# A change to a kernel

A Trainium2 kernel in raw Bass. Each change is traced through the code before it is run; then its result is given, and at the end why.

## The inputs

From the reference program:

~~~python
D_MODEL = 1024
BATCH = 1
SEQ = 512
DEPTH = 2
DEC_BATCH = 8
DEC_SEQ = 1
PAST_LEN = 2048
PAGE_SIZE = 128
MIX_WIDTH = D_MODEL
HEAD_DIM = 64
NSA_WIDTH = MIX_WIDTH // 2
NSA_HEADS = NSA_WIDTH // HEAD_DIM
NSA_KV_HEADS = 2
HEADS_PER_KV = NSA_HEADS // NSA_KV_HEADS
KV_WIDTH = NSA_KV_HEADS * HEAD_DIM
N_BRANCH = 3
CMP_STRIDE = 16
CMP_BLOCK = 2 * CMP_STRIDE
CMP_HIDDEN = HEAD_DIM
SEL_BLOCK = 64
SEL_TOPN = 16
WINDOW = 512
ROPE_THETA = 500000.0
ROPE_DIM = HEAD_DIM // 4
Q_BLOCK = 64
RWKV_WIDTH = MIX_WIDTH - NSA_WIDTH
RWKV_HEAD = 64
RWKV_HEADS = RWKV_WIDTH // RWKV_HEAD
DECAY_LORA = 64
AAA_LORA = 64
GATE_LORA = 128
NSA_PROJ = NSA_WIDTH + 6 * KV_WIDTH + N_BRANCH * NSA_HEADS
RWKV_PROJ = 3 * RWKV_WIDTH + DECAY_LORA + AAA_LORA + GATE_LORA
IN_PROJ = NSA_PROJ + RWKV_PROJ
D_FF = 2816
CONV_WIDTH = 3
NORM_EPS = 1e-6
LNX_EPS = 64e-5
NEG = -1e30
FORCED_SCORE = 1e9
kernel_name = "hybrid_nsa_rwkv7_convffn_step"
~~~

The reference program's inputs, by name, type and shape:

~~~text
x_prompt: float32 [1, 512, 1024]
x_sample: float32 [8, 1, 1024]
cache_kv: float32 [2, 160, 128, 4, 2, 64]
page_table: int32 [8, 16]
state_win: float32 [2, 8, 512, 2, 2, 64]
state_wkv: float32 [2, 8, 8, 64, 64]
state_shift: float32 [2, 8, 1792]
state_conv: float32 [2, 8, 2, 2816]
norm_mix_pre: float32 [2, 1024]
norm_mix_post: float32 [2, 1024]
norm_ffn_pre: float32 [2, 1024]
norm_ffn_post: float32 [2, 1024]
w_in: float32 [2, 1024, 3096]
w_out: float32 [2, 1024, 1024]
cmp_pe: float32 [2, 2, 32, 64]
cmp_w1: float32 [2, 2, 32, 64, 64]
cmp_w2: float32 [2, 2, 64, 64]
rwkv_mu: float32 [2, 1792]
rwkv_w0: float32 [2, 512]
rwkv_w_up: float32 [2, 64, 512]
rwkv_a0: float32 [2, 512]
rwkv_a_up: float32 [2, 64, 512]
rwkv_g_up: float32 [2, 128, 512]
rwkv_k_k: float32 [2, 512]
rwkv_k_a: float32 [2, 512]
rwkv_r_k: float32 [2, 8, 64]
rwkv_lnx_w: float32 [2, 512]
rwkv_lnx_b: float32 [2, 512]
ffn_w_up: float32 [2, 1024, 5632]
ffn_conv_w: float32 [2, 3, 2816]
ffn_conv_b: float32 [2, 2816]
ffn_w_down: float32 [2, 2816, 1024]
~~~

## The kernel

This version passes the check below. Parts that the changes do not touch are left out, as marked.

~~~python
from contextlib import ExitStack
import math
import numpy as np
# ... lines 4 to 9 stand in the diff
AX = mybir.AxisListType.X
P = 128
D_MODEL, SEQ, DEPTH, DEC, PAST, PAGE = 1024, 512, 2, 8, 2048, 128
HD, HEADS, GROUPS = 64, 8, 2
PER = HEADS // GROUPS
TOK = SEQ + DEC
HALF = TOK // 2
KB = D_MODEL // P
PAGES = PAST // PAGE
N_POOL = (DEC * PAGES) + (DEC * PAGES) // 4
STRIDE, BLOCK = 16, 32
NCP = SEQ // STRIDE - 1
# ... lines 22 to 27 left out
RJ = RW // P
RP = 3 * RJ + 2
FF = 2816
FT = FF // P
NT = 10
CH = 64
SC = 128
# ... lines 35 to 38 left out
C_IN, C_GATE = 0, NT + RP
C_OUT = C_GATE + 1
C_UP = C_OUT + KB
# ... lines 42 to 48 stand in the diff
                  ("w0", RJ), ("a0", RJ), ("k_k", RJ), ("k_a", RJ), ("r_k", RJ), ("lnw", RJ),
                  ("lnb", RJ), ("cw0", FT), ("cw1", FT), ("cw2", FT), ("cb", FT)]:
    COLS[_name] = (_n, _n + _w)
    _n += _w
NCOL = _n
# ... lines 54 to 61 stand in the diff
    _n += _w
NCONST = _n
def constants():
    c = np.zeros((P, NCONST), np.float32)
    def put(name, a):
        lo, hi = CONST[name]
        c[:a.shape[0], lo:hi] = a
    p = np.arange(P)
    s64, t64 = np.arange(CH)[:, None], np.arange(CH)[None, :]
    two = lambda a: np.concatenate([a, a], 0)
    put("ident", np.eye(P))
    put("blk", (p[:, None] // HD == p[None, :] // HD).astype(np.float32))
    put("causal", np.where(p[None, :] <= p[:, None], 0.0, NEG))
    rot = np.zeros((P, P))
    half = ROPE // 2
    for g in range(GROUPS):
        for i in range(half):
            rot[g * HD + half + i, g * HD + i] = -1.0
            rot[g * HD + i, g * HD + half + i] = 1.0
    put("rot", rot)
    put("gmask", two(np.concatenate([s64 < t64, s64 <= t64], 1).astype(np.float32)))
    inv = np.float32(THETA) ** (-np.arange(half, dtype=np.float32) / np.float32(half))
    pos = np.concatenate([np.arange(SEQ), np.full(DEC, PAST)]).astype(np.float32)
    ang = (pos[None, :] * inv.astype(np.float32)[:, None]).astype(np.float32)
    cos, sin = np.ones((P, TOK), np.float32), np.zeros((P, TOK), np.float32)
    for g in range(GROUPS):
# ... lines 88 to 95 stand in the diff
           for i in range(LEVELS)]
    put("lev", two(np.concatenate(lev, 1).astype(np.float32)))
    put("lev0t", two(lev[0].T.astype(np.float32)))
    q = np.arange(SEQ).reshape(NQ, P).T
    end = np.arange(NCP) * STRIDE + BLOCK - 1
    put("cmask", np.where(end[None, None, :] <= q[:, :, None], 0.0, NEG).reshape(P, -1))
    c0, s0 = np.arange(NCS) * STRIDE, np.arange(NSEL) * SELB
    put("hit", ((c0[:, None] < s0 + SELB) & (c0[:, None] + BLOCK > s0)).astype(np.float32))
    r = np.arange(ROWS)
    put("same", (r[:, None] // PER == r[None, :] // PER).astype(np.float32))
    put("selb", (r[:, None] // HEADS == np.arange(DEC)[None, :]).astype(np.float32))
    cur = PAST // SELB
# ... lines 108 to 114 stand in the diff
    def go(self, ins):
        self.n += 1
        ins.then_inc(self.sem, 1)
    def settle(self):
        self.eng.wait_ge(self.sem, self.n)
    def do(self, ins):
        self.go(ins)
        self.settle()
    def tell(self, sem):
        self.settle()
        self.eng.sem_inc(sem, 1)
def build(nc, I, O):
# ... lines 127 to 136 stand in the diff
        gate_s = sb("gate_s", [ROWS, 3])
        state = sb("state", [P, RJ, CH])
        rstd = sb("rstd", [P, 2, HALF])
        pages = sb("pages", [1, DEC * PAGES], I32)
# ... lines 141 to 146 stand in the diff
            if reset is not None:
                where[0] = reset
            n = int(np.prod(shape))
            a = arena[:, where[0]:where[0] + n]
            where[0] += n
            assert where[0] <= ARENA, where[0]
            if len(shape) > 1:
                names = "abcde"[:len(shape)]
                a = a.rearrange(f"p ({' '.join(names)}) -> p {' '.join(names)}",
                                **{k: s for k, s in zip(names[1:], shape[1:])})
            return a
        sq = at(KB, TOK, reset=0)
        pr = at(RP, 1 + TOK, reset=0)
        prev_s = at(RP, DEC)
        lora = at(2 * RW)
        rw0 = where[0]
        dif = at(RP, SC)
        xs = at(RP, SC)
        tanw = at(SC)
        siggl = at(SC)
        sw = at(RJ, SC)
        aa = at(RJ, SC)
        gg = at(RJ, SC)
        kk = at(RJ, SC)
        t0 = at(RJ, SC)
        t1 = at(RJ, SC)
        km = at(RJ, SC)
        cum = at(RJ, SC)
        pin = at(RJ, SC)
        pex = at(RJ, SC)
# ... lines 177 to 207 left out
        pt_s = at(PAGES, ROWS)
# ... lines 209 to 228 left out
        rr = at(2, 2)
        cm = at(3, HEADS)
        pp = at(2, 2, WIN, reset=8192)
# ... lines 232 to 237 stand in the diff
        cprev = at(FT, 2, DEC)
# ... lines 239 to 250 stand in the diff
        S = {n: ctx.enter_context(nc.semaphore(n)) for n in names}
        T = {n: ctx.enter_context(nc.semaphore("loop_" + n)) for n in loop_names}
        w_ready = [ctx.enter_context(nc.semaphore(f"w_ready{i}")) for i in range(RING)]
        c_ready = [ctx.enter_context(nc.semaphore(f"c_ready{i}")) for i in range(2)]
        go = {e: ctx.enter_context(nc.semaphore(f"go_{e}")) for e in ("pe", "v", "a", "p")}
# ... lines 256 to 259 left out
        def K(name, rows=P):
            lo, hi = CONST[name]
            return cst[0:rows, lo:hi]
        def C(name, i=None):
            lo, hi = COLS[name]
            return par[:, lo:hi] if i is None else par[:, lo + i:lo + i + 1]
        ident, blk = K("ident"), K("blk")
        eye = K("eye")
        def wide(col, n):
            return col.unsqueeze(2).to_broadcast((P, col.shape[1], n))
        def bank2(b):
            return ps[:, b:b + 2, 0:HALF]
        def halves(a):
            return a.rearrange("p (h n) -> p h n", h=2)
        def b4(i, n=SC):
            return ps[:, i, 0:RJ * n].rearrange("p (j n) -> p j n", j=RJ)
        HALVES = [(h, slice(h * HALF, (h + 1) * HALF)) for h in range(2)]
# ... lines 277 to 282 stand in the diff
            eng.sem_clear(go[who])
        @block.sync
        def _(sp):
            sp.dma_start(cst[:], I["consts"]).then_inc(const_ok, 16)
            sp.dma_start(pages[:], I["pages"]).then_inc(const_ok, 16)
            sp.dma_start(x[:], I["x"].rearrange("k p t -> p k t")).then_inc(const_ok, 16)
            def host_meet(arrive, sems):
                sp.wait_ge(arrive, 4)
                for s in sems:
                    sp.sem_clear(s)
                for e in go:
                    sp.sem_inc(go[e], 1)
            with sp.Fori(0, DEPTH) as l:
                sp.dma_start(par[:], I["cols"][l]).then_inc(S["params"], 16)
                sp.dma_start(prev_s, I["shift"][l].rearrange("p (a b) -> p a b", a=RP)).then_inc(S["params"], 16)
# ... lines 298 to 304 stand in the diff
                sp.dma_start(ss, I["wkv"][l].rearrange("p (a b c) -> p a b c", a=RJ, b=DEC)).then_inc(S["loads_s"], 16)
                for n in range(C_OUT, C_OUT + RING):
                    chunk(n)
                sp.wait_ge(S["rs_out"], 1)
                sp.dma_start(O["wkv_s"][l].rearrange("p (a b c) -> p a b c", a=RJ, b=DEC), ss).then_inc(S["stores"], 16)
                sp.dma_start(O["shift"][l].rearrange("p (a b) -> p a b", a=RP), pr[:, :, SEQ:SEQ + 1 + DEC]).then_inc(S["stores"], 16)
                sp.wait_ge(S["stores"], 32)
                sp.wait_ge(S["gate_ev"], NQ + 1)
                sp.dma_start(gate_s[:], gates[0:DEC, NQ, :].rearrange("b (h n) -> b h n", n=3)).then_inc(S["gs_ready"], 16)
# ... lines 314 to 319 stand in the diff
                        r = slice(g * HD, (g + 1) * HD)
                        sp.dma_start(w1[r, c, :, r], I["w1"][l, c].rearrange("d (k e) -> d k e", k=BLOCK)).then_inc(S["w1_ready"], 16)
                        sp.dma_start(w2[r, c, r], I["w2"][l, c]).then_inc(S["w1_ready"], 16)
                        sp.dma_start(pe_c[r, c, :], I["pe"][l, c]).then_inc(S["w1_ready"], 16)
                sp.wait_ge(S["nsa_ready"], 1)
                sp.dma_start(O["kv"][l].rearrange("p (a b) -> p a b", a=6), nsa[:, 4:NT, :]).then_inc(S["stores"], 16)
# ... lines 326 to 333 stand in the diff
                    if u >= 2:
                        sp.wait_ge(S["c_free"], u - 1)
                    slot, done = cache[:, u % 2, :], c_ready[u % 2]
                    if u == 0:
                        sp.dma_start(slot[:, 0:DEC * WIN].rearrange("p (b n) -> p b n", b=DEC),
                                     I["kwin"][l].rearrange("b p n -> p b n")).then_inc(done, 16)
                        sp.dma_start(slot[:, DEC * WIN:].rearrange("p (b n) -> p b n", b=DEC),
                                     I["vwin"][l].rearrange("b p n -> p b n")).then_inc(done, 16)
                    elif u <= CMP_U:
                        dst = slot.rearrange("p (c b n t) -> p c b n t", c=2, b=2, t=PAGE)
                        for b in range(2):
                            regs = page_regs(2 * (u - 1) + b)
                            for i, r in enumerate(regs):
                                sp.dma_start(dst[:, :, b, i, :], I["kv_cmp"][l * N_POOL + r].rearrange("p (c t) -> p c t", c=2)).then_inc(done, 16)
                    else:
                        src = I["k_sel"] if u < CMP_U + 3 else I["v_sel"]
                        dst = slot.rearrange("p (b n t) -> p b n t", b=4, t=PAGE)
                        for b in range(4):
                            regs = page_regs(4 * ((u - CMP_U - 1) % 2) + b)
                            for i, r in enumerate(regs):
                                sp.dma_start(dst[:, b, i, :], src[l * N_POOL + r]).then_inc(done, 16)
                for n in range(C_OUT + RING, C_UP):
                    chunk(n)
                sp.wait_ge(S["mixed"], 1)
                sp.dma_start(cprev, I["conv"][l].rearrange("p (a b c) -> p a b c", a=FT, b=2)).then_inc(S["loads_s"], 16)
                for n in range(C_UP, N_CHUNK):
                    chunk(n)
                sp.wait_ge(S["ffn_t"], FT)
                sp.dma_start(O["conv_p"][l].rearrange("p (a b) -> p a b", a=FT), cout).then_inc(S["stores"], 16)
                sp.dma_start(O["conv_s"][l].rearrange("p (a b c) -> p a b c", a=FT, b=2), couts).then_inc(S["stores"], 16)
                sp.wait_ge(S["stores"], 16 * (6 + DEC))
                host_meet(S["arrive"], list(S.values()) + w_ready + c_ready)
            sp.dma_start(O["y"].rearrange("k p t -> p k t"), x[:]).then_inc(const_ok, 16)
            sp.wait_ge(const_ok, 64)
        @block.tensor
# ... lines 369 to 377 stand in the diff
                    pe.wait_ge(S["evac_v"], dense_n[0] - 2)
# ... lines 379 to 392 stand in the diff
                pe.wait_ge(S["norm_sq"], norm_n[0] + 1)
                for h, cols in HALVES:
                    for k in range(KB):
                        last = mmul(ps[:, 6 + h, 0:HALF], ones[:], src[:, k, cols], start=(k == 0), stop=(k == KB - 1))
                last.then_inc(S["norm_mm"], 1)
                norm_n[0] += 1
            pe.wait_ge(ones_ok, 1)
            pe.wait_ge(const_ok, 48)
# ... lines 401 to 409 stand in the diff
                    n = P if t < NQ else DEC
                    if t >= 1:
                        pe.wait_ge(S["gate_ev"], t)
                    for k in range(KB):
# ... lines 414 to 420 stand in the diff
                        c = slice(j * P, (j + 1) * P)
                        mmul(ps[:, 0, j * n:(j + 1) * n], lora[0:HD, c], tanw[0:HD, 0:n], start=True, stop=True)
# ... lines 423 to 425 left out
                pe.wait_ge(S["evac_a"], NT + RP)
                pe.wait_ge(S["evac_v"], NT + RP)
                pe.wait_ge(S["params"], 48)
# ... lines 429 to 431 left out
                mmul(ps[:, 3, 0:RJ * DEC], blk, t0[:, :, 0:DEC], start=True, stop=True).then_inc(S["rs_mm"], 1)
                pe.wait_ge(S["rs_prep"], 1)
                mmul(ps[:, 3, 0:RJ * DEC], blk, t1[:, :, 0:DEC], start=True, stop=True)
                for part in range(2):
                    for j in range(RJ):
                        for b in range(DEC):
                            for h in range(2):
                                r = slice(h * HD, (h + 1) * HD)
# ... lines 440 to 442 left out
                                else:
                                    last = mmul(ps[r, 4 + j, b * CH:(b + 1) * CH],
                                                xs[r, 2 * RJ + j, b:b + 1].to_broadcast((HD, HD)), eye[r, :], start=True, stop=True)
# ... lines 446 to 454 left out
                for i, src in ((5, kk), (6, t0)):
                    pe.wait_ge(S["rs_prep"], i)
                    mmul(ps[:, 1, 0:RJ * DEC], onesblk[:], src[:, :, 0:DEC], start=True, stop=True).then_inc(S["rs_mm"], 1)
                pe.wait_ge(S["rs_out"], 1)
                with pe.Fori(0, SEQ // SC) as _sc:
                    lora_products(SC, (T["act1"], 1), T["lora1"])
                    pe.wait_ge(T["x1"], 2)
                    mmul(ps[:, 3, :], blk, t0, start=True, stop=True).then_inc(T["kk1"], 1)
                    pe.wait_ge(T["prep"], 1)
                    mmul(ps[:, 3, :], blk, t1, start=True, stop=True).then_inc(T["kk1"], 1)
# ... lines 465 to 479 left out
                    for n, src in ((1, bt), (2, kt), (4, None)):
                        if n == 4:
                            pe.wait_ge(T["gmask"], 1)
# ... lines 483 to 505 left out
                    pe.wait_ge(T["inv_z"], LEVELS)
# ... lines 507 to 542 left out
                        last = mmul(ps[:, h, 0:HALF], K("rot"), nsa[:, tile, cols], start=True, stop=True)
# ... lines 544 to 633 left out
                mmul(ps[0:DEC, 4, 0:ROWS], K("selb", ROWS), diag[0:ROWS, 1, :], start=True, stop=True).then_inc(S["ss_mm"], 1)
# ... lines 635 to 641 left out
                for u in range(1, CMP_U + 1):
# ... lines 643 to 647 left out
                    last.then_inc(S["cmp_h"], 1)
                    pe.wait_ge(S["cmp_h"], u)
                    pe.sem_inc(S["c_free"], 1)
                    pe.wait_ge(S["cmp_act"], u)
                    if u >= 2:
                        pe.wait_ge(S["cmp_k"], u - 1)
# ... lines 654 to 656 left out
                    last.then_inc(S["cmp_o"], 1)
                pe.wait_ge(S["cmp_k"], CMP_U)
# ... lines 659 to 662 left out
                mmul(ps[0:NCS, 1, 0:ROWS], pcs[0:ROWS, 0:NCS], K("same", ROWS), start=True, stop=True).then_inc(S["ss_mm"], 1)
                pe.wait_ge(S["ss_v"], 6)
                mmul(ps[0:ROWS, 2, 0:NSEL], impt[0:NCS, :], K("hit", NCS), start=True, stop=True)
                nc.tensor.transpose(ps[0:NCS, 3, 0:ROWS], pcs[0:ROWS, 0:NCS], ident[0:ROWS, 0:ROWS]).then_inc(S["ss_mm"], 1)
# ... lines 667 to 676 left out
                for b in range(DEC):
                    last = mmul(ps[0:ROWS, 4, 0:1], qpad[:, b, :], nsa[:, 6, SEQ + b:SEQ + b + 1], start=(b == 0), stop=(b == DEC - 1))
# ... lines 679 to 681 left out
                for k in range(PAGES):
                    nc.tensor.transpose(ps[:, k // 8, (k % 8) * ROWS:(k % 8 + 1) * ROWS], flat[0:ROWS, k * P:(k + 1) * P], ident[0:ROWS, 0:ROWS])
                mmul(ps[0:DEC, 2, 0:ROWS], K("selb", ROWS), diag[0:ROWS, 0, :], start=True, stop=True).then_inc(S["ss_mm"], 1)
                pe.wait_ge(S["ss_v"], 10)
                mmul(ps[:, 7, 0:ROWS], vnew[0:DEC, 0, :], pnew[0:DEC, 0, :], stop=False, **sink)
                for half in range(2):
                    slot = unit(CMP_U + 3 + half).rearrange("p (b n t) -> p b n t", b=4, t=PAGE)
                    for b in range(4):
                        s = 4 * half + b
                        for k in range(PAGES):
                            last = mmul(ps[:, 7, s * HEADS:(s + 1) * HEADS], slot[:, b, k, :], pt_s[:, k, s * HEADS:(s + 1) * HEADS],
                                        stop=(s == DEC - 1 and k == PAGES - 1), **sink)
# ... lines 694 to 708 stand in the diff
        @block.scalar
        def _(act):
            o = Order(act, S["a_own"])
            A = nc.scalar.activation
            act.wait_ge(const_ok, 48)
            with act.Fori(0, DEPTH) as _l:
                o.n = 0
                n_dense = [0]
                def norm_root(n):
                    act.wait_ge(S["norm_v"], n)
                    o.do(A(rstd[:], rstd[:], ACT.Sqrt))
# ... lines 720 to 735 stand in the diff
                    act.wait_ge(S["gate_mm"], t + 1)
                    o.do(A(gates[0:n, t, :], ps[0:n, 6, 0:24], ACT.Sigmoid))
                    o.tell(S["gate_ev"])
                act.wait_ge(S["params"], 48)
# ... lines 740 to 744 left out
                for j in range(RJ):
                    o.go(A(sw[:, j, 0:DEC], ps[:, 0, j * DEC:(j + 1) * DEC], ACT.Sigmoid, bias=C("w0", j)))
                    o.go(A(aa[:, j, 0:DEC], ps[:, 1, j * DEC:(j + 1) * DEC], ACT.Sigmoid, bias=C("a0", j)))
                    o.go(A(gg[:, j, 0:DEC], ps[:, 2, j * DEC:(j + 1) * DEC], ACT.Copy))
# ... lines 749 to 751 left out
                o.go(A(pin[:, :, 0:DEC], sw[:, :, 0:DEC], ACT.Exp, scale=-math.exp(-0.5)))
# ... lines 753 to 757 left out
                with act.Fori(0, SEQ // SC) as _sc:
# ... lines 759 to 821 left out
                def pt_evac(u):
# ... lines 823 to 826 left out
                    o.go(A(ppt[:, u % 2, 0, 0:(t + 1) * P], ps[:, 4, 0:(t + 1) * P], ACT.Copy))
# ... lines 828 to 840 left out
                for u in range(1, CMP_U + 1):
                    act.wait_ge(S["cmp_h"], u)
                    if u >= 2:
                        act.wait_ge(S["cmp_o"], u - 1)
                    for c in range(2):
                        o.go(A(hid[:, c, :, 0:NCS], ps[:, c, 0:2 * NCS].rearrange("p (b n) -> p b n", b=2), ACT.Gelu_apprx_tanh, bias=cb[:, c:c + 1]))
                    o.tell(S["cmp_act"])
                act.wait_ge(S["ss_v"], 4)
                o.go(A(pcs[0:ROWS, 0:NCS], ps[0:ROWS, 0, 0:NCS], ACT.Exp, bias=sm[0:ROWS, 4:5], accum_out=sm[0:ROWS, 5:6]))
                o.tell(S["ss_a"])
                act.wait_ge(S["ss_v"], 8)
# ... lines 852 to 868 stand in the diff
                        act.sem_inc(S["evac_a"], 1)
                        continue
# ... lines 871 to 884 stand in the diff
                squares(sq2, hm)
                norm_root(4)
                meet(act, "a", S["arrive"])
        @block.gpsimd
        def _(pool):
            o = Order(pool, S["p_own"])
# ... lines 891 to 893 left out
            pool.sem_inc(ones_ok, 1)
            pool.wait_ge(const_ok, 48)
            with pool.Fori(0, DEPTH) as _l:
                o.n = 0
                with pool.Fori(0, SEQ // SC) as _sc:
                    q = Order(pool, T["lp"])
                    pool.wait_ge(T["gmask"], 2)
                    for lv in range(1, LEVELS):
                        lo = CONST["lev"][0] + lv * CH
                        m = cst[:, lo:lo + CH].unsqueeze(1).to_broadcast((P, RJ, CH))
# ... lines 904 to 910 left out
                for i in range(FT):
                    pool.wait_ge(S["evac_a"], NT + RP + KB + 2 * i + 1)
                    if i == 0:
                        pool.wait_ge(S["loads_s"], 32)
                    o.go(g.tensor_copy(cout[:, i, :], gx[:, i % 2, SEQ:SEQ + 2]))
                    o.go(g.tensor_copy(couts[:, i, 0, :], cprev[:, i, 1, :]))
                    o.go(g.tensor_copy(couts[:, i, 1, :], gx[:, i % 2, 2 + SEQ:2 + TOK]))
                    o.tell(S["ffn_t"])
                meet(pool, "p", S["arrive"])
        @block.vector
        def _(dve):
            o = Order(dve, S["v_own"])
            v = nc.vector
            MUL, ADD, SUB, MAX = ALU.mult, ALU.add, ALU.subtract, ALU.max
            LD = -math.exp(-0.5)
            dve.wait_ge(const_ok, 48)
            o.do(v.tensor_scalar(onesblk[:], blk, 1.0 / HD, None, MUL))
            with dve.Fori(0, DEPTH) as _l:
                dve.sem_clear(S["v_own"])
                o.n = 0
                n_dense = [0]
                def norm_inv(n):
                    dve.wait_ge(S["norm_mm"], n)
                    o.do(v.tensor_scalar(rstd[:], bank2(6), EPS, None, ADD))
                    o.do(v.reciprocal(rstd[:], rstd[:]))
                    o.tell(S["norm_v"])
                    dve.wait_ge(S["norm_a"], n)
# ... lines 938 to 954 stand in the diff
                    q.do(v.tensor_tensor(dif[:, :, 0:n], dif[:, :, 0:n], wide(C("mu"), n), MUL))
                    q.do(v.tensor_tensor(xs[:, :, 0:n], dif[:, :, 0:n], cur, ADD))
                def key_squares(q, n):
                    q.do(v.tensor_tensor(kk[:, :, 0:n], xs[:, RJ:2 * RJ, 0:n], wide(C("k_k"), n), MUL))
                    q.do(v.tensor_tensor(t0[:, :, 0:n], kk[:, :, 0:n], kk[:, :, 0:n], MUL))
                def keys(q, n, b_out):
# ... lines 961 to 963 left out
                    q.do(v.scalar_tensor_tensor(t0[:, :, 0:n], aa[:, :, 0:n], -1.0, wide(C("k_a"), n), ADD, MUL))
# ... lines 965 to 967 left out
                    q.do(v.tensor_tensor(t1[:, :, 0:n], t1[:, :, 0:n], wide(C("r_k"), n), MUL))
                def finish(q, n, rkv, dst):
                    q.do(v.tensor_tensor(kk[:, :, 0:n], kk[:, :, 0:n], t1[:, :, 0:n], MUL))
                    q.do(v.tensor_tensor(kk[:, :, 0:n], kk[:, :, 0:n], wide(C("lnw"), n), MUL))
                    q.do(v.tensor_tensor(kk[:, :, 0:n], kk[:, :, 0:n], wide(C("lnb"), n), ADD))
                    q.do(v.tensor_tensor(t0[:, :, 0:n], rkv, xs[:, 2 * RJ:3 * RJ, 0:n], MUL))
                    q.do(v.tensor_tensor(kk[:, :, 0:n], kk[:, :, 0:n], t0[:, :, 0:n], ADD))
                    q.do(v.tensor_tensor(dst, kk[:, :, 0:n], gg[:, :, 0:n], MUL))
                dve.wait_ge(S["evac_a"], NT + RP)
                dve.wait_ge(S["evac_v"], NT + RP)
                mix(o, DEC, pr[:, :, 1 + SEQ:1 + TOK], prev_s)
# ... lines 979 to 1015 left out
                with dve.Fori(0, SEQ // SC) as sc:
# ... lines 1017 to 1024 left out
                    q.do(v.tensor_tensor_scan(flat(cum), K("scan"), flat(sw), 0.0, MUL, ADD))
# ... lines 1026 to 1046 left out
                    lo = CONST["lev"][0]
                    lev0 = cst[:, lo:lo + CH].unsqueeze(1).to_broadcast((P, RJ, CH))
                    eye8 = eye.unsqueeze(1).to_broadcast((P, 2 * RJ, CH))
# ... lines 1050 to 1054 left out
                    q.do(v.tensor_tensor(w8, bank8(0), K("lev0t").unsqueeze(1).to_broadcast((P, 2 * RJ, CH)), MUL))
# ... lines 1056 to 1058 left out
                    for lv in range(1, LEVELS):
                        dve.wait_ge(T["inv_d"], lv)
                        q.go(v.tensor_tensor(z8, z8, bank8(6), ADD))
                        if lv < LEVELS - 1:
# ... lines 1063 to 1071 left out
                    q.do(v.tensor_tensor(kk, kk, b4(1), SUB))
# ... lines 1073 to 1075 left out
                    q.do(v.tensor_scalar(t1, b4(2), LNX_EPS, None, ADD))
                    q.do(v.reciprocal(t1, t1))
                    q.tell(T["var_v"])
# ... lines 1079 to 1089 stand in the diff
                def maxima(u):
                    t, n, b, s = UNITS[u][0], (UNITS[u][0] + 1) * P, 2 * (u % 2), u % 2
                    dve.wait_ge(S["sc_mm"], u + 1)
                    d = ps[:, b:b + 2, t * P:(t + 1) * P]
                    o.do(v.tensor_tensor(d, d, K("causal").unsqueeze(1).to_broadcast((P, 2, P)), ADD))
# ... lines 1095 to 1105 left out
                def pt_evac(u):
# ... lines 1107 to 1112 left out
                    if u % HEADS == HEADS - 1:
                        dve.wait_ge(S["pv"], u + 1)
                        o.go(v.tensor_copy(hm[:, 0:PER, t * P:(t + 1) * P], b4(6)))
                        o.tell(S["o_ev"])
                def compressed(t):
                    dve.wait_ge(S["at_mm"], 4 * t + 2)
                    lo = CONST["cmask"][0] + t * NCP
# ... lines 1120 to 1136 left out
                dve.wait_ge(S["gate_ev"], NQ + 1)
# ... lines 1138 to 1179 left out
                for u in range(1, CMP_U + 1):
                    dve.wait_ge(S["cmp_o"], u)
# ... lines 1182 to 1197 left out
                o.do(v.tensor_tensor(work[R, :], ps[R, 2, 0:NSEL], K("keep", ROWS), MUL))
                o.tell(S["ss_v"])
                o.do(v.tensor_tensor(work[R, :], work[R, :], K("force", ROWS), ADD))
                for _ in range(2):
# ... lines 1202 to 1214 left out
                o.do(v.tensor_scalar(diag[R, 0, :], ident[R, 0:ROWS], fs[R, PAST:PAST + 1], None, MUL))
# ... lines 1216 to 1220 left out
                dve.wait_ge(S["ss_mm"], 8)
                for g in range(GROUPS):
                    r = slice(g * HD, (g + 1) * HD)
# ... lines 1224 to 1230 stand in the diff
                        o.go(v.scalar_tensor_tensor(src[:, k, :], src[:, k, :], C(g, k), rs, MUL, MUL))
                    o.settle()
                    for k in range(KB):
                        o.go(v.tensor_tensor(x[:, k, :], x[:, k, :], src[:, k, :], ADD))
                    o.settle()
                norm_inv(2)
                add_normed(hf, "mix_post")
# ... lines 1238 to 1246 stand in the diff
                    n = NT + RP + KB + 2 * i + 1
                    dve.wait_ge(S["evac_a"], n)
                    if i >= 2:
                        dve.wait_ge(S["ffn_h"], i - 1)
                    p_, s_ = cv[:, s, 0:SEQ], cv[:, s, SEQ:TOK]
                    o.go(v.tensor_scalar(p_, gx[:, s, 0:SEQ], C("cw0", i), C("cb", i), MUL, ADD))
                    o.do(v.tensor_scalar(s_, cprev[:, i, 0, :], C("cw0", i), C("cb", i), MUL, ADD))
                    o.go(v.scalar_tensor_tensor(p_, gx[:, s, 1:1 + SEQ], C("cw1", i), p_, MUL, ADD))
                    o.do(v.scalar_tensor_tensor(s_, cprev[:, i, 1, :], C("cw1", i), s_, MUL, ADD))
# ... lines 1256 to 1272 stand in the diff
                meet(dve, "v", S["arrive"])
HEAD_ORDER = [g * PER + i for i in range(PER) for g in range(GROUPS)]
def tiles(a):
    return np.swapaxes(a.reshape(a.shape[:-1] + (-1, P)), -1, -2)
def weight_chunks(w_in, w_out, w_up, w_down):
    q_cols = np.concatenate([np.arange(h * HD, (h + 1) * HD) for h in HEAD_ORDER])
    nsa_w = HEADS * HD
    kv_w = 6 * P
    out = np.zeros((DEPTH, N_CHUNK, P, KB, P), w_in.dtype)
    def put(at, w):
        k, m = w.shape[1] // P, w.shape[2] // P
        t = w.reshape(DEPTH, k, P, m, P).transpose(0, 3, 2, 1, 4)
        for i in range(m):
            for c in range(-(-k // KB)):
                part = t[:, i, :, c * KB:(c + 1) * KB]
                out[:, at, :, 0:part.shape[2]] = part
                at += 1
        return at
# ... lines 1291 to 1293 left out
    n = put(0, np.concatenate([wq, rest, w_in[:, :, nsa_w + kv_w + 24:]], 2))
    flat = out.reshape(DEPTH, N_CHUNK, P, KB * P)
    flat[:, n, :, 0:KB * 24] = gate.reshape(DEPTH, KB, P, 24).transpose(0, 2, 1, 3).reshape(DEPTH, P, KB * 24)
    n = put(n + 1, np.concatenate([w_out[:, q_cols], w_out[:, nsa_w:]], 1))
    up = np.stack([w_up[:, :, 0:FF].reshape(DEPTH, D_MODEL, FT, P), w_up[:, :, FF:].reshape(DEPTH, D_MODEL, FT, P)], 3)
    n = put(n, up.reshape(DEPTH, D_MODEL, 2 * FF))
    n = put(n, w_down)
    assert n == N_CHUNK
    return flat
OUTS = {
    "y": (KB, P, TOK), "kv": (DEPTH, P, 6 * TOK), "win_old": (DEPTH, DEC, (WIN - 1) * 2 * P),
    "wkv_p": (DEPTH, P, RJ * CH), "wkv_s": (DEPTH, P, RJ * DEC * CH), "shift": (DEPTH, P, RP * (1 + DEC)),
    "conv_p": (DEPTH, P, FT * 2), "conv_s": (DEPTH, P, FT * 2 * DEC),
}
def kernel(x_prompt, x_sample, cache_kv, page_table, state_win, state_wkv, state_shift, state_conv,
# ... lines 1309 to 1316 left out
    cache = arr(cache_kv).reshape(DEPTH * N_POOL, PAGE, 4, P)
# ... lines 1318 to 1320 left out
    lora = np.concatenate([np.concatenate([arr(rwkv_w_up), arr(rwkv_a_up)], 1), arr(rwkv_g_up)], 2)
    wkv = arr(state_wkv).reshape(DEPTH, DEC, RJ, 2, HD, HD)
    cols = {"mix_pre": norm_mix_pre, "mix_post": norm_mix_post, "ffn_pre": norm_ffn_pre, "ffn_post": norm_ffn_post,
            "mu": rwkv_mu, "w0": rwkv_w0, "a0": rwkv_a0, "k_k": rwkv_k_k, "k_a": rwkv_k_a,
# ... lines 1325 to 1331 stand in the diff
        "shift": arr(state_shift).reshape(DEPTH, DEC, RP, P).transpose(0, 3, 2, 1).reshape(DEPTH, P, -1),
        "lora": lora,
# ... lines 1334 to 1341 left out
        "kv_cmp": fm[:, :, 0:2].reshape(DEPTH * N_POOL, P, 2 * PAGE),
        "k_sel": fm[:, :, 2],
        "v_sel": cache[:, :, 3],
        "conv": arr(state_conv).reshape(DEPTH, DEC, 2, FT, P).transpose(0, 4, 3, 2, 1).reshape(DEPTH, P, -1),
    }
    nc = bacc.Bacc("TRN2", target_bir_lowering=False, num_devices=1)
    arrays, I, O = {}, {}, {}
    for name, a in inputs.items():
        a = np.ascontiguousarray(a)
        arrays["in_" + name] = a
        I[name] = nc.dram_tensor("in_" + name, a.shape, mybir.dt.from_np(a.dtype), kind="ExternalInput").ap()
    for name, shape in OUTS.items():
        O[name] = nc.dram_tensor("out_" + name, shape, F32, kind="ExternalOutput").ap()
    build(nc, I, O)
    res = run_bass_kernel_spmd(nc, [arrays], core_ids=[0]).results[0]
    r = {n: np.asarray(res["out_" + n]) for n in OUTS}
    y = r["y"].reshape(D_MODEL, TOK).T
    kv = r["kv"].reshape(DEPTH, GROUPS, HD, 6, TOK).transpose(0, 4, 3, 1, 2)
    win_new = np.concatenate([r["win_old"].reshape(DEPTH, DEC, WIN - 1, 2, GROUPS, HD), kv[:, SEQ:, None, 4:6]], 2)
# ... lines 1361 to 1367 left out
    return tuple(np.ascontiguousarray(a) for a in outs)
~~~

## The check

Each version is built for the chip and then run in the instruction-level simulator with its race detector on. The run must end, and the outputs must be finite and agree with the reference within bounds. A version can fail by a data race, a semaphore race, a deadlock, NaN or inf, wrong values, a read of memory that it has not written, or a refusal by the build. The simulator fills memory that was never written with NaN and refuses most reads of bytes that still belong to an earlier tile.

## Change 1, to the kernel above

~~~diff
--- before.py
+++ after.py
@@ -4,6 +4,7 @@
 import concourse.bass as bass
 from concourse import mybir
 F32 = mybir.dt.float32
+F32R = mybir.dt.float32r
 I32 = mybir.dt.int32
 ALU = mybir.AluOpType
 ACT = mybir.ActivationFunctionType
@@ -42,7 +43,8 @@
 C_DOWN = C_UP + 2 * FT
 DCH = [(0, 8), (8, 16), (16, FT)]
 N_CHUNK = C_DOWN + 3 * KB
-RING = 4
+RING = 3
+RING_HI = 2
 COLS = {}
 _n = 0
 for _name, _w in [("mix_pre", KB), ("mix_post", KB), ("ffn_pre", KB), ("ffn_post", KB), ("mu", RP),
@@ -54,8 +56,7 @@
 LEVELS = 6
 CONST = {}
 _n = 0
-for _name, _w in [("ident", P), ("blk", P), ("causal", P), ("rot", P), ("gmask", P), ("cos", TOK),
-                  ("sin", TOK), ("scan", RJ * SC), ("eye", CH), ("lev", LEVELS * CH), ("lev0t", CH),
+for _name, _w in [("ident", P), ("blk", P), ("causal", P), ("rot", P), ("gmask", P), ("scan", RJ * SC), ("eye", CH), ("lev", LEVELS * CH), ("lev0t", CH),
                   ("cmask", NQ * NCP), ("hit", NSEL), ("same", ROWS), ("selb", DEC),
                   ("keep", NSEL), ("force", NSEL)]:
     CONST[_name] = (_n, _n + _w)
@@ -88,8 +89,6 @@
         for k in range(2):
             r = slice(g * HD + k * half, g * HD + (k + 1) * half)
             cos[r], sin[r] = np.cos(ang), np.sin(ang)
-    put("cos", cos)
-    put("sin", sin)
     put("scan", np.tile((np.arange(RJ * SC) % CH != 0).astype(np.float32), (P, 1)))
     put("eye", two(np.eye(CH)))
     lev = [(s64 // (2 << i) == t64 // (2 << i)) & (s64 // (1 << i) % 2 == 0) & (t64 // (1 << i) % 2 == 1)
@@ -108,7 +107,7 @@
     forced = np.isin(np.arange(NSEL), [0, cur, cur - 1]).astype(np.float32)
     put("keep", np.tile(1.0 - forced, (ROWS, 1)))
     put("force", np.tile(forced * 1e9, (ROWS, 1)))
-    return c
+    return c, np.concatenate([cos, sin], 1)
 class Order:
     def __init__(self, eng, sem):
         self.eng, self.sem, self.n = eng, sem, 0
@@ -127,10 +126,15 @@
     with ExitStack() as ctx:
         def sb(name, shape, dt=F32):
             return ctx.enter_context(nc.sbuf_tensor(name, shape, dt))
+        def at_bytes(name, base, floats, shape):
+            return nc.alloc_sbuf_tensor_at(name, shape, F32R, offset=base + 4 * floats)
         x = sb("x", [P, KB, TOK])
         hm = sb("hm", [P, KB, TOK])
         nsa = sb("nsa", [P, NT, TOK])
+        ring_base = nc.sbuf_base
         ring = sb("ring", [P, RING, KB * P])
+        ring_lo = at_bytes("ring_lo", ring_base, 0, [P, RING, KB * P])
+        ring_hi = sb("ring_hi", [P, RING_HI, KB * P], F32R)
         cst = sb("cst", [P, NCONST])
         par = sb("par", [P, NCOL])
         gates = sb("gates", [P, NQ + 1, 24])
@@ -141,6 +145,7 @@
         ones = sb("ones", [P, P])
         onesblk = sb("onesblk", [P, P])
         ARENA = 30900
+        arena_base = nc.sbuf_base
         arena = sb("arena", [P, ARENA])
         where = [0]
         def at(*shape, reset=None):
@@ -232,6 +237,7 @@
         pcp = at(HEADS, P)
         tr = at(TOK, reset=0)
         tr2 = at(TOK)
+        trig = at(2, TOK)
         hf = at(FT, TOK, reset=0)
         gx = at(2, 2 + TOK)
         cv = at(2, TOK)
@@ -239,12 +245,17 @@
         cout = at(FT, 2)
         couts = at(FT, 2, DEC)
         sq2 = at(KB, TOK)
+        HS = 20480
+        hm_hi = at_bytes("hm_hi", arena_base, HS, [P, KB, TOK])
+        hm_lo = at_bytes("hm_lo", arena_base, HS + KB * TOK, [P, KB, TOK])
+        hf_lo = at_bytes("hf_lo", arena_base, 0, [P, FT, TOK])
+        hf_hi = at_bytes("hf_hi", arena_base, 14272, [P, FT, TOK])
         ps = ctx.enter_context(nc.psum_tensor("ps", [P, 8, 512], F32))
-        names = ("arrive v_own a_own p_own params w_free dense evac_a evac_v gate_mm gate_ev norm_sq norm_mm "
+        names = ("arrive v_own a_own p_own params w_used evac_a evac_v gate_mm gate_ev norm_sq norm_mm "
                  "norm_v norm_a norm_h rs_x rs_act rs_lora rs_prep rs_mm rs_var rs_out gs_ready loads_s stores "
                  "rope_mm rope_ok nsa_ready w1_zero w1_ready vt_mm vt_ev cmpp_mm gelu_p kcp_ok at_mm pc_sub pc_exp "
                  "pc_ok pcp_ok sc_mm mx ex sc_v pt_mm pt_ev_a pt_ev_v pv o_ev qpad_ok ss_mm ss_v ss_a c_free "
-                 "cmp_h cmp_act cmp_o cmp_k mixed ffn_c ffn_act ffn_h ffn_t").split()
+                 "cmp_h cmp_act cmp_o cmp_k mixed ffn_c ffn_act ffn_h ffn_t w_hi w_lo s_hi s_lo trig_ok").split()
         loop_names = ("l_arrive lv la lp x1 act1 lora1 sig1 ld_ok kk1 root1 exp1 prep gmm gmask nmm mm_ok inv_q inv_qc "
                       "inv_d inv_z tm_mm tm_ev rh_mm rh_ev u_mm u_ev ds_mm s_ok y_ev mean_mm yc var_mm var_v "
                       "var_a").split()
@@ -277,6 +288,11 @@
         UNITS = [(t, i, g) for t in range(NQ) for i in range(PER) for g in range(GROUPS)]
         CMP_U = DEC // 2
         N_UNIT = 1 + CMP_U + 4
+        def tile_done(n):
+            if n < NT + RP:
+                return n + 1
+            down = n - (NT + RP + KB + 2 * FT)
+            return n + 2 if down < 0 else C_DOWN + 3 * (down + 1)
         def meet(eng, who, arrive):
             eng.sem_inc(arrive, 1)
             eng.wait_ge(go[who], 1)
@@ -298,7 +314,7 @@
                 sp.dma_start(lora, I["lora"][l]).then_inc(S["params"], 16)
                 def chunk(n):
                     if n >= RING:
-                        sp.wait_ge(S["w_free"], n - RING + 1)
+                        sp.wait_ge(S["w_used"], n - RING + 1)
                     sp.dma_start(ring[:, n % RING, :], I["w"][l, n]).then_inc(w_ready[n % RING], 16)
                 for n in range(C_OUT):
                     chunk(n)
@@ -314,6 +330,7 @@
                 with sp.Fori(0, SEQ // SC) as _sc:
                     host_meet(T["l_arrive"], list(T.values()))
                 sp.dma_start(O["wkv_p"][l].rearrange("p (a b) -> p a b", a=RJ), state[:]).then_inc(S["stores"], 16)
+                sp.dma_start(trig, I["trig"].rearrange("p (a t) -> p a t", a=2)).then_inc(S["trig_ok"], 16)
                 sp.wait_ge(S["w1_zero"], 1)
                 for c in range(2):
                     for g in range(GROUPS):
@@ -326,8 +343,9 @@
                 for b in range(DEC):
                     sp.dma_start(O["win_old"][l, b], I["win"][l, b]).then_inc(S["stores"], 16)
                 def page_regs(b):
-                    return [sp.value_load(pages[0:1, b * PAGES + i:b * PAGES + i + 1], min_val=0, max_val=N_POOL - 1)
-                            for i in range(PAGES)]
+                    _, pages_b = nc.values_load_multi_w_load_instructions(
+                        pages[0:1, b * PAGES:(b + 1) * PAGES], engines=[mybir.EngineType.SP], min_val=0, max_val=N_POOL - 1)
+                    return pages_b
                 for u in range(N_UNIT):
                     if u == 1:
                         sp.wait_ge(S["o_ev"], NQ)
@@ -369,9 +387,12 @@
         def _(pe):
             mmul = nc.tensor.matmul
             def w_wait(n):
-                pe.wait_ge(w_ready[n % RING], 16 * (n // RING + 1))
+                if n == C_GATE:
+                    pe.wait_ge(w_ready[n % RING], 16 * (n // RING + 1))
+                else:
+                    pe.wait_ge(S["w_lo"], n + 1 - (n > C_GATE))
             dense_n = [0]
-            def dense_tile(chunks, src):
+            def dense_tile(chunks, hi, lo, first=None):
                 b = 2 * (dense_n[0] % 3)
                 if dense_n[0] >= 3:
                     pe.wait_ge(S["evac_a"], dense_n[0] - 2)
@@ -379,14 +400,16 @@
                 for ci, (n, k0, k1) in enumerate(chunks):
                     w_wait(n)
                     for k in range(k0, k1):
+                        if first is not None:
+                            pe.wait_ge(S["s_lo"], first + k + 1)
+                        w = slice((k - k0) * P, (k - k0 + 1) * P)
+                        wh, wl = ring_hi[:, n % RING_HI, w], ring_lo[:, n % RING, w]
                         for h, cols in HALVES:
-                            last = mmul(ps[:, b + h, 0:HALF], ring[:, n % RING, (k - k0) * P:(k - k0 + 1) * P],
-                                        src[:, k, cols], start=(k == 0), stop=(ci == len(chunks) - 1 and k == k1 - 1))
-                    if ci < len(chunks) - 1:
-                        last.then_inc(S["w_free"], 1)
-                last.then_inc(S["dense"], 1)
-                pe.wait_ge(S["dense"], dense_n[0] + 1)
-                pe.sem_inc(S["w_free"], 1)
+                            out = ps[:, b + h, 0:HALF]
+                            mmul(out, wh, hi[:, k, cols], start=(k == 0), stop=False)
+                            mmul(out, wh, lo[:, k, cols], start=False, stop=False)
+                            last = mmul(out, wl, hi[:, k, cols], start=False, stop=(ci == len(chunks) - 1 and k == k1 - 1))
+                    last.then_inc(S["w_used"], 1)
                 dense_n[0] += 1
             norm_n = [0]
             def norm(src):
@@ -401,9 +424,8 @@
             with pe.Fori(0, DEPTH) as _l:
                 dense_n[0] = norm_n[0] = 0
                 norm(sq)
-                pe.wait_ge(S["norm_h"], 1)
                 for m in range(NT + RP):
-                    dense_tile([(m, 0, KB)], hm)
+                    dense_tile([(m, 0, KB)], hm_hi, hm_lo, 0 if m == 0 else None)
                 w_wait(C_GATE)
                 wg = ring[:, C_GATE % RING, 0:KB * 24].rearrange("p (k n) -> p k n", k=KB)
                 for t in range(NQ + 1):
@@ -414,7 +436,7 @@
                         last = mmul(ps[0:n, 6, 0:24], hm[:, k, t * P:t * P + n], wg[:, k, :], start=(k == 0), stop=(k == KB - 1))
                     last.then_inc(S["gate_mm"], 1)
                 pe.wait_ge(S["gate_mm"], NQ + 1)
-                pe.sem_inc(S["w_free"], 1)
+                pe.sem_inc(S["w_used"], 1)
                 def lora_products(n, ready, done):
                     pe.wait_ge(*ready)
                     for j in range(RJ):
@@ -694,15 +716,13 @@
                 last.then_inc(S["ss_mm"], 1)
                 pe.wait_ge(S["mixed"], 1)
                 for m in range(KB):
-                    dense_tile([(C_OUT + m, 0, KB)], hm)
+                    dense_tile([(C_OUT + m, 0, KB)], hm_hi, hm_lo, KB if m == 0 else None)
                 norm(sq2)
                 norm(sq2)
-                pe.wait_ge(S["norm_h"], 3)
                 for m in range(2 * FT):
-                    dense_tile([(C_UP + m, 0, KB)], hm)
-                pe.wait_ge(S["ffn_h"], FT)
+                    dense_tile([(C_UP + m, 0, KB)], hm_hi, hm_lo, 2 * KB if m == 0 else None)
                 for m in range(KB):
-                    dense_tile([(C_DOWN + 3 * m + i, a, b) for i, (a, b) in enumerate(DCH)], hf)
+                    dense_tile([(C_DOWN + 3 * m + i, a, b) for i, (a, b) in enumerate(DCH)], hf_hi, hf_lo, 3 * KB if m == 0 else None)
                 norm(sq2)
                 pe.wait_ge(S["norm_mm"], 4)
                 meet(pe, "pe", S["arrive"])
@@ -720,16 +740,31 @@
                     o.tell(S["norm_a"])
                 def evac(dst):
                     n = n_dense[0]
-                    act.wait_ge(S["dense"], n + 1)
+                    act.wait_ge(S["w_used"], tile_done(n))
                     A(dst, ps[:, 2 * (n % 3), 0:HALF], ACT.Copy).then_inc(S["evac_a"], 1)
                     n_dense[0] += 1
+                def split_w(*chunks):
+                    for n in chunks:
+                        if n != C_GATE and n < N_CHUNK:
+                            act.wait_ge(w_ready[n % RING], 16 * (n // RING + 1))
+                            if n >= RING_HI:
+                                act.wait_ge(S["w_used"], n - RING_HI + 1)
+                            A(ring_hi[:, n % RING_HI, :], ring[:, n % RING, :], ACT.Copy).then_inc(S["w_hi"], 1)
+                def split_s(dst, src, k):
+                    A(dst[:, k, :], src[:, k, :], ACT.Copy).then_inc(S["s_hi"], 1)
                 def squares(dst, src):
                     for k in range(KB):
                         o.go(A(dst[:, k, :], src[:, k, :], ACT.Square))
                     o.tell(S["norm_sq"])
                 squares(sq, x)
+                split_w(0, 1)
                 norm_root(1)
+                for k in range(KB):
+                    act.wait_ge(S["norm_h"], k + 1)
+                    split_s(hm_hi, hm, k)
                 for m in range(NT + RP):
+                    if m + 2 < C_GATE:
+                        split_w(m + 2)
                     evac(nsa[:, m, 0:HALF] if m < NT else pr[:, m - NT, 1:1 + HALF])
                 for t in range(NQ + 1):
                     n = P if t < NQ else DEC
@@ -852,17 +887,25 @@
                 flat = ssel.rearrange("p a b -> p (a b)")
                 o.go(A(flat[0:ROWS, 0:PAST + 1], flat[0:ROWS, 0:PAST + 1], ACT.Exp, bias=sm[0:ROWS, 8:9], accum_out=sm[0:ROWS, 9:10]))
                 o.tell(S["ss_a"])
+                split_w(C_OUT, C_OUT + 1)
                 act.wait_ge(S["mixed"], 1)
+                for k in range(KB):
+                    split_s(hm_hi, hm, k)
                 for m in range(KB):
+                    split_w(C_OUT + m + 2)
                     evac(hf[:, m, 0:HALF])
                 act.wait_ge(S["evac_a"], NT + RP + KB)
                 act.wait_ge(S["evac_v"], NT + RP + KB)
                 squares(sq2, hf)
                 norm_root(2)
-                act.wait_ge(S["norm_h"], 2)
+                act.wait_ge(S["norm_h"], KB + 1)
                 squares(sq2, x)
                 norm_root(3)
+                for k in range(KB):
+                    act.wait_ge(S["norm_h"], KB + 1 + k + 1)
+                    split_s(hm_hi, hm, k)
                 for m in range(2 * FT):
+                    split_w(C_UP + m + 2)
                     i, n = m // 2, n_dense[0]
                     n_dense[0] += 1
                     if m % 2:
@@ -871,14 +914,19 @@
                     if i >= 2:
                         act.wait_ge(S["ffn_c"], i - 1)
                         act.wait_ge(S["ffn_t"], i - 1)
-                    act.wait_ge(S["dense"], n + 1)
+                    act.wait_ge(S["w_used"], tile_done(n))
                     for h in range(2):
                         o.go(A(gx[:, i % 2, 2 + h * HALF:2 + (h + 1) * HALF], ps[:, 2 * (n % 3) + h, 0:HALF], ACT.Copy))
                     o.tell(S["evac_a"])
                     act.wait_ge(S["ffn_c"], i + 1)
                     o.go(A(cv[:, i % 2, :], cv[:, i % 2, :], ACT.Gelu_apprx_tanh))
                     o.tell(S["ffn_act"])
+                act.wait_ge(S["w_used"], C_DOWN)
+                for k in range(FT):
+                    act.wait_ge(S["ffn_h"], k + 1)
+                    split_s(hf_hi, hf, k)
                 for m in range(KB):
+                    split_w(*(C_DOWN + 3 * m + i for i in (2, 3, 4)))
                     evac(hm[:, m, 0:HALF])
                 act.wait_ge(S["evac_a"], NT + RP + 2 * KB + 2 * FT)
                 act.wait_ge(S["evac_v"], NT + RP + 2 * KB + 2 * FT)
@@ -938,17 +986,33 @@
                 rs = rstd[:].rearrange("p h n -> p (h n)")
                 def evac(dst):
                     n = n_dense[0]
-                    dve.wait_ge(S["dense"], n + 1)
+                    dve.wait_ge(S["w_used"], tile_done(n))
                     v.tensor_copy(dst, ps[:, 2 * (n % 3) + 1, 0:HALF]).then_inc(S["evac_v"], 1)
                     n_dense[0] += 1
+                n_split = [0, 0]
+                def split_w(*chunks):
+                    for n in chunks:
+                        if n != C_GATE and n < N_CHUNK:
+                            n_split[0] += 1
+                            dve.wait_ge(S["w_hi"], n_split[0])
+                            r = ring[:, n % RING, :]
+                            v.tensor_tensor(ring_lo[:, n % RING, :], r, ring_hi[:, n % RING_HI, :], SUB).then_inc(S["w_lo"], 1)
+                def split_s(dst, src, hi, blocks):
+                    for k in range(blocks):
+                        n_split[1] += 1
+                        dve.wait_ge(S["s_hi"], n_split[1])
+                        v.tensor_tensor(dst[:, k, :], src[:, k, :], hi[:, k, :], SUB).then_inc(S["s_lo"], 1)
                 dve.wait_ge(S["params"], 48)
+                split_w(0, 1)
                 norm_inv(1)
                 for k in range(KB):
-                    o.go(v.scalar_tensor_tensor(hm[:, k, :], x[:, k, :], C("mix_pre", k), rs, MUL, MUL))
-                o.tell(S["norm_h"])
+                    v.scalar_tensor_tensor(hm[:, k, :], x[:, k, :], C("mix_pre", k), rs, MUL, MUL).then_inc(S["norm_h"], 1)
+                split_s(hm_lo, hm, hm_hi, KB)
                 o.go(v.memset(pr[:, :, 0:1], 0.0))
                 o.go(v.memset(state[:], 0.0))
                 for m in range(NT + RP):
+                    if m + 2 < C_GATE:
+                        split_w(m + 2)
                     evac(nsa[:, m, HALF:TOK] if m < NT else pr[:, m - NT, 1 + HALF:1 + TOK])
                 def mix(q, n, cur, prev):
                     q.do(v.tensor_tensor(dif[:, :, 0:n], prev, cur, SUB))
@@ -1079,11 +1143,12 @@
                     dve.wait_ge(T["var_a"], 1)
                     finish(q, SC, rk, hm[:, RJ:2 * RJ, bass.ds(sc * SC, SC)])
                     meet(dve, "v", T["l_arrive"])
+                dve.wait_ge(S["trig_ok"], 16)
                 for n, tile in enumerate((0, 1, 2, 3, 4, 6, 8)):
                     scale = HD ** -0.5 if tile < 4 else 1.0
-                    o.go(v.scalar_tensor_tensor(tr, nsa[:, tile, :], scale, K("cos"), MUL, MUL))
+                    o.go(v.scalar_tensor_tensor(tr, nsa[:, tile, :], scale, trig[:, 0, :], MUL, MUL))
                     dve.wait_ge(S["rope_mm"], n + 1)
-                    o.do(v.scalar_tensor_tensor(halves(tr2), bank2(0), scale, halves(K("sin")), MUL, MUL))
+                    o.do(v.scalar_tensor_tensor(halves(tr2), bank2(0), scale, halves(trig[:, 1, :]), MUL, MUL))
                     o.do(v.tensor_tensor(nsa[:, tile, :], tr, tr2, ADD))
                     o.tell(S["rope_ok"])
                 o.tell(S["nsa_ready"])
@@ -1224,7 +1289,10 @@
                     src = ps[r, 7, 0:ROWS].rearrange("p (b h) -> p h b", h=HEADS)[:, g * PER:(g + 1) * PER, :]
                     o.go(v.tensor_copy(hm[r, 0:PER, SEQ:TOK], src))
                 o.tell(S["mixed"])
+                split_w(C_OUT, C_OUT + 1)
+                split_s(hm_lo, hm, hm_hi, KB)
                 for m in range(KB):
+                    split_w(C_OUT + m + 2)
                     evac(hf[:, m, HALF:TOK])
                 def add_normed(src, g):
                     for k in range(KB):
@@ -1238,9 +1306,9 @@
                 o.tell(S["norm_h"])
                 norm_inv(3)
                 for k in range(KB):
-                    o.go(v.scalar_tensor_tensor(hm[:, k, :], x[:, k, :], C("ffn_pre", k), rs, MUL, MUL))
-                o.go(v.memset(gx[:, :, 0:2], 0.0))
-                o.tell(S["norm_h"])
+                    v.scalar_tensor_tensor(hm[:, k, :], x[:, k, :], C("ffn_pre", k), rs, MUL, MUL).then_inc(S["norm_h"], 1)
+                split_s(hm_lo, hm, hm_hi, KB)
+                o.do(v.memset(gx[:, :, 0:2], 0.0))
                 dve.wait_ge(S["loads_s"], 32)
                 def conv(i):
                     s = i % 2
@@ -1256,17 +1324,21 @@
                     o.go(v.scalar_tensor_tensor(cv[:, s, :], gx[:, s, 2:2 + TOK], C("cw2", i), cv[:, s, :], MUL, ADD))
                     o.tell(S["ffn_c"])
                 for i in range(FT):
+                    split_w(C_UP + 2 * i + 2)
                     dve.sem_inc(S["evac_v"], 1)
                     conv(i)
                     n_dense[0] += 1
                     n = n_dense[0]
-                    dve.wait_ge(S["dense"], n + 1)
+                    split_w(C_UP + 2 * i + 3)
+                    dve.wait_ge(S["w_used"], tile_done(n))
                     dve.wait_ge(S["ffn_act"], i + 1)
                     o.do(v.tensor_tensor(halves(hf[:, i, :]), halves(cv[:, i % 2, :]), bank2(2 * (n % 3)), MUL))
                     dve.sem_inc(S["evac_v"], 1)
                     dve.sem_inc(S["ffn_h"], 1)
                     n_dense[0] += 1
+                split_s(hf_lo, hf, hf_hi, FT)
                 for m in range(KB):
+                    split_w(*(C_DOWN + 3 * m + i for i in (2, 3, 4)))
                     evac(hm[:, m, HALF:TOK])
                 norm_inv(4)
                 add_normed(hm, "ffn_post")
@@ -1325,7 +1397,8 @@
             "r_k": arr(rwkv_r_k).reshape(DEPTH, RW), "lnw": rwkv_lnx_w, "lnb": rwkv_lnx_b,
             "cw0": conv_w[:, 0], "cw1": conv_w[:, 1], "cw2": conv_w[:, 2], "cb": ffn_conv_b}
     inputs = {
-        "consts": constants(),
+        "consts": constants()[0],
+        "trig": constants()[1],
         "pages": arr(page_table).reshape(1, -1),
         "x": np.concatenate([xp, xs], 0).T.reshape(KB, P, TOK),
         "cols": np.concatenate([tiles(arr(cols[n])) for n in COLS], 2),
~~~

### Trace

1. Hunks in diff order:
- `F32R` is added. `RING` goes 4 to 3, and `RING_HI = 2`.
- `cos`/`sin` leave `CONST` (1040 floats). `constants()` returns a pair.
- `ring_lo` aliases `ring`. `ring_hi` is new. `hm_hi`, `hm_lo`, `hf_lo`, `hf_hi` are placed over `arena`. `trig` sits at arena 1040..2080.
- `w_free` and `dense` become `w_used`. `w_hi w_lo s_hi s_lo trig_ok` are new. `tile_done` is new.
- SP: `chunk` waits on `w_used`, a `trig` DMA is added, and `page_regs` uses a multi-load.
- PE: `dense_tile` issues three products. Waits on `norm_h` and `ffn_h` go.
- ACT and DVE: `split_w`, `split_s`. `norm_h` is counted per block.

2. Space. Before: ring 4·4096 = 16384 B. After: 3·4096 + 2·4096 = 20480 B, which is +4096. `cst` loses 1040·4 = 4160 B. The net is 64 B less, and the aliases use `alloc_sbuf_tensor_at` at a given offset. Is `nc.sbuf_base` the exact start of the next tensor? The printed lines take it directly before each `sb`; the builder's padding rule is not visible, so nothing is concluded against it.

3. Arena addresses. `hf` 0..11440, `gx` to 12484, `cv` to 13524, `cprev` to 13876, `cout` to 13920, `couts` to 14272, `sq2` to 18432. `hm_hi` is 20480..24640 and `hm_lo` ..28800, below 30900. `hf_hi` is 14272..25712: it starts where `couts` ends, and covers `sq2`, `hm_hi` and part of `hm_lo`. `hf_lo` is exactly `hf`.

4. Does `hf_hi` overwrite live `hm_hi`/`hm_lo`? ACT first does `act.wait_ge(S["w_used"], C_DOWN)`. C_DOWN = 33 + 44 = 77, so chunks 0..76 are finished, every up product included. `sq2` was last read by an earlier norm on PE. It is written again only after `evac_a` and `evac_v` reach 84, when tile 83 has been computed. No overlap remains.

5. Ring of three. `chunk(n)` waits `w_used >= n-2`, so chunk n-3 is finished. Chunk 3 waits for 1, chunk 27 for 25 (the gate's `pe.sem_inc`), chunk 100 for 98. The readers of chunk n-3 were ACT (before `w_hi`), DVE (before `w_lo`) and PE (which waits `w_lo`). That chain covers all three, and also the in-place write of `ring_lo`.

6. Hi ring of two. ACT waits `w_used >= n-1`: chunk n-2 is done, with DVE's read of that slot before it. Chunk 26 takes slot 0, whose last user was 22, as gate chunk 24 is skipped.

7. Split numbering. ACT and DVE split 0, 1, then 2..23, then 25, 26, then 27..34. The up loop does 35..78, and the down loop 79..100, with 101 and 102 rejected by `n < N_CHUNK`. PE waits `w_lo >= n+1-(n > C_GATE)`: chunk 23 needs 24, chunk 25 needs 25, chunk 100 needs 100. These agree with the order of increments.

8. `tile_done`: tile 0 gives 1, tile 23 gives 24, tile 24 (chunk 25) gives 26, tile 75 gives 77, tile 76 gives 80, tile 83 gives 101. Each equals the count after that tile's last chunk.

9. Deadlock in the first phase? ACT trip m splits m+2 and waits for chunk m, and chunk m was split two trips earlier. DVE follows `w_hi`. PE's bank wait needs tile m-3 evacuated, which lies behind both engines. It advances.

10. Deadlock at the output projection? SP loads 25..27 early. Chunk 28 waits `w_used >= 26`, met by PE after `mixed`. ACT splits 25 and 26 before waiting `mixed`, which DVE tells before needing them. Chunk 33 follows 32 and `cprev`, and 32 asks only for 30.

11. Deadlock in the up loop, the tightest place? At i = 0 both split 35 after chunk 33. ACT fills `gx`; DVE runs `conv(0)` and increments `ffn_c`; ACT finishes Gelu, then at m = 1 splits 36 after chunk 34. Chunk 34 was already split and its bank is freed by tile 30. DVE reaches `split_w(C_UP + 2 * i + 3)` = 36 afterwards. At i = 21 the splits are 77 and 78, with `w_used` 76 and 77. PE needs nothing beyond chunk 76 for them. No cycle.

12. Down loop. ACT finishes 22 state splits, then 79, 80, 81 need `w_used` 78, 79, 80. PE runs 77 and 78 from earlier splits and 79 after its own. Tile 76 then gives 80. DVE's `split_s` on `hf` follows `s_hi`, and its last `split_w` mirrors ACT. Trip 7 splits only chunk 100.

13. State splits. `s_lo` totals 8, 16, 24, 46; PE's `first` is 0, 8, 16, 24. `norm_h` runs 1..8, then 9 from the residual, then 10..17, matching ACT's `KB + 1` and `KB + 1 + k + 1`. DVE reads `hm` without `o.settle()`. The Trainium skill says a same-engine read-after-write needs a semaphore. Here `s_hi` is that wait, because ACT's copy waited for the matching `norm_h` increment. The mixed case is settled by `o.tell(S["mixed"])`.

14. Removed waits. PE's `norm_h` and `ffn_h` waits are carried by `s_lo`. The gate's fp32 read of `hm` follows the same chain. `gx`'s memset no longer precedes `norm_h`, yet ACT writes columns 2 onward only, and `o.do` settles it before `conv`.

15. PSUM. Per bank, the first product has `start=(k == 0)`, the other two `False`. The halves lie in separate banks, 260 fp32 each. The skill's zero region is one bank, so neither half clears the other. Operand pairs are F32R with F32R, written under that dtype by ACT or DVE.

16. Values: hi·hi + hi·lo + lo·hi drops only lo·lo, a tiny term. The gate chunk is never split and stays fp32.

17. `trig`. Its DMA overwrites old `pr` columns. `host_meet` for the last chunk has collected four arrivals, and the `shift` store was awaited with `stores` 32. DVE waits `trig_ok` 16, and the semaphore is cleared with `S`. Which other arena tensors share 1040..2080 in the rope phase (`w1` perhaps) stands in left-out lines.

18. Does the `ss` load hit `hm_hi`? SP issues it after `chunk(24)`, that is at `w_used >= 22`, while tiles 22 and 23 may still read `hm_hi` and `hm_lo`. The address of `ss` (2048 floats) is in left-out lines; the printed run of RWKV buffers reaches 17390 at `pex`. No overlap is shown.

19. `hm_hi` after `mixed`: the attention scratch there was used by PE, ACT, DVE, GpSimd and the SP loads, all ended before the final `ps` bank 7 copy that `mixed` follows. Layer end: last `w_lo` 100 was awaited by PE and `w_used` 101 by ACT and DVE, so the clears are ordered.

20. The printed counts all close. The riskiest new access is `hm_hi`/`hm_lo` laid over the arena beside the early `ss` DMA, a possible race that no visible line establishes. For the largest overlay, `hf_hi`, `act.wait_ge(S["w_used"], C_DOWN)` closes it. The forecast is a pass, with residual doubt over unseen arena addresses and builder calls.

Verdict before the run: it passes the check (chance of passing: 73 in 100).

### Result

The version passed the check.

## Why change 1 passed

A near version failed with a data race:

~~~text
RaceCondition: Single-core race (core 0)
READ(arena) without proper synchronization with prior op WRITE(arena) which is DVE instruction #726, but this READ is only synchronized with DVE instructions through #725.
Prior Instruction I-17384 : DVE Memset out=[dt.float32@arena_set+11440:[[30900, 128], [522, 2], [1, 2]]] mode=Const constant=0  update:S[v_own]++1
[cut]
~~~

From that version to this one:

~~~diff
--- before.py
+++ after.py
@@ -1309,5 +1309,5 @@
                     v.scalar_tensor_tensor(hm[:, k, :], x[:, k, :], C("ffn_pre", k), rs, MUL, MUL).then_inc(S["norm_h"], 1)
                 split_s(hm_lo, hm, hm_hi, KB)
-                o.go(v.memset(gx[:, :, 0:2], 0.0))
+                o.do(v.memset(gx[:, :, 0:2], 0.0))
                 dve.wait_ge(S["loads_s"], 32)
                 def conv(i):
~~~

The place most easily broken is the zeroing of the two lead columns of `gx`. In the kernel before the change, `o.go(v.memset(gx[:, :, 0:2], 0.0))` was followed by `o.tell(S["norm_h"])`, whose `settle` waited on `v_own`. The change counts `norm_h` per block by attached increments, so that `tell` goes and its wait with it.

The line that keeps it right is `o.do(v.memset(gx[:, :, 0:2], 0.0))`, which waits on `v_own` at once. The near version had `o.go`. Its message names a DVE Memset at arena offset 11440 with a `v_own` increment; 22 · 520 = 11440 is where `gx` starts.

The message does not name the reader. Likely it is the first instruction of `conv(0)`, which reads `gx[:, s, 0:SEQ]`. It waits for `evac_a` at 33, which ACT gives after `w_used`. PE reaches that only after `s_lo` 24, the last increment of `split_s(hm_lo, hm, hm_hi, KB)`. That instruction stands just before the memset, which fits #725 synchronized and #726 not (likely).

The deciding rule is in the message and in the Trainium skill's page on VectorE: DVE's queue order does not make a same-engine read after a write safe; a semaphore does.

The trace in hindsight. The forecast was right. Step 14 decided it: "`o.do` settles it before `conv`" is the line whose absence failed the near version. Steps 2, 17, 18 and 19 rested on unprinted matter: the padding behind `nc.sbuf_base`, the arena tensors under `trig`, the address of `ss`, and the attention scratch. The pass settles these doubts for the simulator: no race was reported at `trig`, at the `ss` load or at the overlays, and the build took the placed tensors and the F32R operands. A run on a chip is not run.

To carry over. When a change replaces a trailing `tell` by increments attached to single instructions, list every other instruction that the `tell` also settled, and check that a DVE write later read on DVE is still covered by a wait or an explicit drain.
